# Per-head sums (key norm, bonus) as 64x64 matmuls over two PSUM banks, waits moved behind weight matmuls, group-norm squares pre-added on GpSimd

A Trainium2 kernel in raw Bass, reviewed for correctness before it was run.

## The reference

~~~python
import jax, jax.numpy as jnp
from jax import lax
import numpy as np
D_MODEL = 2048
BATCH = 1
SEQ = 256
DEPTH = 1
BRANCH_W = D_MODEL // 2
N_BRANCH = 3
RW_HEAD = 64
RW_HEADS = BRANCH_W // RW_HEAD
RW_DECAY_RANK = 64
RW_AAA_RANK = 64
RW_LN_EPS = 64e-5
RW_COLS = 4 * BRANCH_W + RW_DECAY_RANK + RW_AAA_RANK
SSD_HEAD = 64
SSD_HEADS = BRANCH_W // SSD_HEAD
SSD_GROUPS = 4
SSD_STATE = 128
SSD_CONV = 4
SSD_CHUNK = 128
SSD_XBC = BRANCH_W + 2 * SSD_GROUPS * SSD_STATE
SSD_COLS = BRANCH_W + SSD_XBC + SSD_HEADS
SSD_NORM_EPS = 1e-5
SC_CONV = 3
SC_COLS = 4 * BRANCH_W
GATE_COLS = N_BRANCH * D_MODEL
IN_COLS = RW_COLS + SSD_COLS + SC_COLS + GATE_COLS
NORM_EPS = 1e-6
kernel_name = "hybrid_rwkv7_mamba2_shortconv_gated_merge"
def rmsnorm(x, w, eps=NORM_EPS):
    x32 = x.astype(jnp.float32)
    y = x32 * lax.rsqrt(jnp.mean(x32 * x32, axis=-1, keepdims=True) + eps)
    return (y * w.astype(jnp.float32)).astype(x.dtype)
def causal_dwconv(x, w):
    k_width, ch = w.shape
    return lax.conv_general_dilated(
        x, w[:, None, :].astype(x.dtype), window_strides=(1,),
        padding=[(k_width - 1, 0)], dimension_numbers=('NWC', 'WIO', 'NWC'),
        feature_group_count=ch)
def token_shift(p, mu):
    prev = jnp.pad(p, ((0, 0), (1, 0), (0, 0)))[:, :-1]
    return p + mu * (prev - p)
def rwkv7_branch(pa, mu, w0, w2, a0, a2, k_k, k_a, r_k, ln_w, ln_b):
    bsz, seq, _ = pa.shape
    pa = token_shift(pa.astype(jnp.float32), mu)
    r, k, v, g, dw, da = jnp.split(
        pa, [BRANCH_W, 2 * BRANCH_W, 3 * BRANCH_W, 4 * BRANCH_W, 4 * BRANCH_W + RW_DECAY_RANK], axis=-1)
    log_w = -jax.nn.softplus(-(w0 + jnp.tanh(dw) @ w2)) - 0.5
    decay = jnp.exp(-jnp.exp(log_w))
    a = jax.nn.sigmoid(a0 + da @ a2)
    kk = k * k_k
    k = k * (1.0 + (a - 1.0) * k_a)
    heads = lambda t: t.reshape(bsz, seq, RW_HEADS, RW_HEAD)
    r, k, v, kk, a, decay = (heads(t) for t in (r, k, v, kk, a, decay))
    kh = kk / jnp.maximum(jnp.sqrt(jnp.sum(kk * kk, axis=-1, keepdims=True)), 1e-12)
    bvec = kh * a
    def step(s, inp):
        r_t, w_t, k_t, v_t, kh_t, b_t = inp
        sa = jnp.einsum('bhvk,bhk->bhv', s, kh_t)
        s = s * w_t[:, :, None, :] - sa[..., None] * b_t[:, :, None, :] + v_t[..., None] * k_t[:, :, None, :]
        return s, jnp.einsum('bhvk,bhk->bhv', s, r_t)
    tm = lambda t: jnp.moveaxis(t, 1, 0)
    s0 = jnp.zeros((bsz, RW_HEADS, RW_HEAD, RW_HEAD), jnp.float32)
    _, y = lax.scan(step, s0, (tm(r), tm(decay), tm(k), tm(v), tm(kh), tm(bvec)))
    y = jnp.moveaxis(y, 0, 1)
    mean = jnp.mean(y, axis=-1, keepdims=True)
    var = jnp.mean(jnp.square(y - mean), axis=-1, keepdims=True)
    yn = (y - mean) * lax.rsqrt(var + RW_LN_EPS)
    yn = yn * ln_w.reshape(RW_HEADS, RW_HEAD) + ln_b.reshape(RW_HEADS, RW_HEAD)
    bonus = jnp.sum(r * k * r_k, axis=-1, keepdims=True) * v
    return (yn + bonus).reshape(bsz, seq, BRANCH_W) * jax.nn.silu(g)
def ssd_chunked(xdt, da, bm, cm):
    bsz, seq, n_heads, hd = xdt.shape
    n_chunks = seq // SSD_CHUNK
    hpg = n_heads // SSD_GROUPS
    xc = xdt.reshape(bsz, n_chunks, SSD_CHUNK, SSD_GROUPS, hpg, hd)
    bc = bm.reshape(bsz, n_chunks, SSD_CHUNK, SSD_GROUPS, SSD_STATE)
    cc = cm.reshape(bsz, n_chunks, SSD_CHUNK, SSD_GROUPS, SSD_STATE)
    a_cs = jnp.cumsum(da.reshape(bsz, n_chunks, SSD_CHUNK, SSD_GROUPS, hpg).transpose(0, 1, 3, 4, 2), axis=-1)
    causal = jnp.tril(jnp.ones((SSD_CHUNK, SSD_CHUNK), dtype=bool))
    seg = jnp.exp(jnp.where(causal, a_cs[..., :, None] - a_cs[..., None, :], -jnp.inf))
    scores = jnp.einsum('bclgn,bcsgn->bcgls', cc, bc)
    y_diag = jnp.einsum('bcgjls,bcsgjp->bclgjp', scores[:, :, :, None] * seg, xc)
    decay_to_end = jnp.exp(a_cs[..., -1:] - a_cs)
    chunk_states = jnp.einsum('bclgn,bcgjl,bclgjp->bcgjpn', bc, decay_to_end, xc)
    chunk_decay = jnp.exp(a_cs[..., -1])
    def carry_state(s, inp):
        st, dec = inp
        return s * dec[..., None, None] + st, s
    s0 = jnp.zeros((bsz, SSD_GROUPS, hpg, hd, SSD_STATE), xc.dtype)
    _, s_in = lax.scan(carry_state, s0, (jnp.moveaxis(chunk_states, 1, 0), jnp.moveaxis(chunk_decay, 1, 0)))
    s_in = jnp.moveaxis(s_in, 0, 1)
    y_off = jnp.einsum('bclgn,bcgjpn,bcgjl->bclgjp', cc, s_in, jnp.exp(a_cs))
    return (y_diag + y_off).reshape(bsz, seq, n_heads, hd)
def mamba2_branch(pb, conv_w, conv_b, dt_bias, a_log, d_skip, norm_w):
    bsz, seq, _ = pb.shape
    z, xbc, dt = jnp.split(pb, [BRANCH_W, BRANCH_W + SSD_XBC], axis=-1)
    xbc = jax.nn.silu(causal_dwconv(xbc, conv_w) + conv_b)
    xs, bm, cm = jnp.split(xbc, [BRANCH_W, BRANCH_W + SSD_GROUPS * SSD_STATE], axis=-1)
    xs = xs.reshape(bsz, seq, SSD_HEADS, SSD_HEAD).astype(jnp.float32)
    bm = bm.reshape(bsz, seq, SSD_GROUPS, SSD_STATE).astype(jnp.float32)
    cm = cm.reshape(bsz, seq, SSD_GROUPS, SSD_STATE).astype(jnp.float32)
    dt = jax.nn.softplus(dt.astype(jnp.float32) + dt_bias)
    a = -jnp.exp(a_log.astype(jnp.float32))
    y = ssd_chunked(xs * dt[..., None], dt * a, bm, cm)
    y = y + d_skip[:, None] * xs
    y = y.reshape(bsz, seq, BRANCH_W) * jax.nn.silu(z.astype(jnp.float32))
    y = rmsnorm(y.reshape(bsz, seq, SSD_GROUPS, BRANCH_W // SSD_GROUPS),
                norm_w.reshape(SSD_GROUPS, BRANCH_W // SSD_GROUPS), SSD_NORM_EPS)
    return y.reshape(bsz, seq, BRANCH_W)
def short_conv_branch(pc, conv_w):
    bg, cg, xin, g = jnp.split(pc, 4, axis=-1)
    return bg * causal_dwconv(cg * xin, conv_w) * jax.nn.silu(g)
def setup_inputs(seed: int = 0) -> dict:
    key = jax.random.key(seed)
    ks = jax.random.split(key, 24)
    f32 = jnp.float32
    nrm = lambda k, shape, s: jax.random.normal(k, shape, f32) * s
    dt0 = jnp.exp(jax.random.uniform(ks[14], (DEPTH, SSD_HEADS), f32) * (np.log(0.1) - np.log(0.001)) + np.log(0.001))
    return {
        'x': nrm(ks[0], (BATCH, SEQ, D_MODEL), 1.0),
        'norm_w': 1.0 + nrm(ks[1], (DEPTH, D_MODEL), 0.05),
        'w_in': nrm(ks[2], (DEPTH, D_MODEL, IN_COLS), D_MODEL ** -0.5),
        'rw_mu': jax.random.uniform(ks[3], (DEPTH, RW_COLS), f32),
        'rw_w0': jax.random.uniform(ks[4], (DEPTH, BRANCH_W), f32, -6.0, 1.0),
        'rw_w2': nrm(ks[5], (DEPTH, RW_DECAY_RANK, BRANCH_W), 0.5 * RW_DECAY_RANK ** -0.5),
        'rw_a0': nrm(ks[6], (DEPTH, BRANCH_W), 0.5),
        'rw_a2': nrm(ks[7], (DEPTH, RW_AAA_RANK, BRANCH_W), 0.5 * RW_AAA_RANK ** -0.5),
        'rw_kk': 0.85 + nrm(ks[8], (DEPTH, BRANCH_W), 0.05),
        'rw_ka': 1.0 + nrm(ks[9], (DEPTH, BRANCH_W), 0.05),
        'rw_rk': nrm(ks[10], (DEPTH, RW_HEADS, RW_HEAD), 0.1),
        'rw_ln_w': 1.0 + nrm(ks[11], (DEPTH, BRANCH_W), 0.05),
        'rw_ln_b': nrm(ks[12], (DEPTH, BRANCH_W), 0.01),
        'ssd_conv_w': nrm(ks[13], (DEPTH, SSD_CONV, SSD_XBC), SSD_CONV ** -0.5),
        'ssd_conv_b': nrm(ks[15], (DEPTH, SSD_XBC), 0.01),
        'ssd_dt_bias': dt0 + jnp.log(-jnp.expm1(-dt0)),
        'ssd_a_log': jnp.log(jax.random.uniform(ks[16], (DEPTH, SSD_HEADS), f32, 1.0, 16.0)),
        'ssd_d': 1.0 + nrm(ks[17], (DEPTH, SSD_HEADS), 0.1),
        'ssd_norm_w': 1.0 + nrm(ks[18], (DEPTH, BRANCH_W), 0.05),
        'sc_conv_w': nrm(ks[19], (DEPTH, SC_CONV, BRANCH_W), SC_CONV ** -0.5),
        'w_branch': nrm(ks[20], (DEPTH, N_BRANCH, BRANCH_W, D_MODEL), BRANCH_W ** -0.5),
        'w_out': nrm(ks[21], (DEPTH, D_MODEL, D_MODEL), D_MODEL ** -0.5),
        'final_norm_w': 1.0 + nrm(ks[22], (D_MODEL,), 0.05),
    }
def reference(x, norm_w, w_in, rw_mu, rw_w0, rw_w2, rw_a0, rw_a2, rw_kk, rw_ka, rw_rk,
              rw_ln_w, rw_ln_b, ssd_conv_w, ssd_conv_b, ssd_dt_bias, ssd_a_log, ssd_d,
              ssd_norm_w, sc_conv_w, w_branch, w_out, final_norm_w):
    bsz, seq, _ = x.shape
    for l in range(DEPTH):
        h = rmsnorm(x, norm_w[l])
        p = h @ w_in[l]
        pa, pb, pc, pg = jnp.split(
            p, [RW_COLS, RW_COLS + SSD_COLS, RW_COLS + SSD_COLS + SC_COLS], axis=-1)
        oa = rwkv7_branch(pa, rw_mu[l], rw_w0[l], rw_w2[l], rw_a0[l], rw_a2[l], rw_kk[l],
                          rw_ka[l], rw_rk[l], rw_ln_w[l], rw_ln_b[l]).astype(x.dtype)
        ob = mamba2_branch(pb, ssd_conv_w[l], ssd_conv_b[l], ssd_dt_bias[l], ssd_a_log[l],
                           ssd_d[l], ssd_norm_w[l]).astype(x.dtype)
        oc = short_conv_branch(pc, sc_conv_w[l]).astype(x.dtype)
        o = jnp.stack([oa, ob, oc], axis=2)
        yb = jnp.einsum('btnw,nwd->btnd', o, w_branch[l])
        gates = jax.nn.sigmoid(pg.reshape(bsz, seq, N_BRANCH, D_MODEL))
        merged = jnp.sum(gates * yb, axis=2)
        x = x + merged @ w_out[l]
    return rmsnorm(x, final_norm_w)
_drawn_inputs = setup_inputs
def setup_inputs(seed=0):
    import zlib
    import numpy as np
    out = dict(_drawn_inputs(seed))
    spreads = {}
    factors = {'rw_w2': 8.0,
     'rw_kk': 28.144,
     'rw_ka': 4.437,
     'rw_ln_w': 5.436,
     'rw_ln_b': 41.175,
     'ssd_conv_b': 8.0,
     'ssd_d': 2.846,
     'ssd_norm_w': 3.939}
    for name, (base, spread) in spreads.items():
        noise = np.random.default_rng([zlib.crc32(name.encode()), seed]).standard_normal(out[name].shape)
        drawn = base * np.exp(spread * noise) if base else spread * noise
        out[name] = __import__('jax').numpy.asarray(drawn.astype(out[name].dtype))
    for name, factor in factors.items():
        out[name] = (out[name] * factor).astype(out[name].dtype)
    return out
~~~

## The kernel before

This version passed the check below.

Parts that the change does not touch are left out, as marked.

~~~python
from contextlib import ExitStack
import numpy as np
import concourse.bass as bass
from concourse import mybir
F32 = mybir.dt.float32
F32R = mybir.dt.float32r
ALU = mybir.AluOpType
ACT = mybir.ActivationFunctionType
AX = mybir.AxisListType
P = 128
D = 2048
T = 256
W = 1024
KT = D // P
CT = W // P
NG, NS = 4, 128
RW0 = 0
RANKS = 4 * W
SSD0 = RANKS + 128
DT0 = SSD0 + 2 * W + 2 * NG * NS
SC0 = DT0 + 16
GATE0 = SC0 + 4 * W
EXP_M_HALF = float(np.exp(-0.5))
RING = 4
KC = 4
CW = 256
OW = 512
OUT_BANK = (2, 0, 2, 0)
X_BANK = (4, 5, 6, 7, 0, 1)
BLK = 16
CL = 64
NC = T // CL
CPB = P // CL
MU, W0, A0, KK, KA, RK, LNW, LNB, NW, SNW = 0, 33, 41, 49, 57, 65, 73, 81, 89, 105
ROWS0 = 113
CVW, CVB, SCW = 128, 192, 208
ROWS1 = 104
PRE_STRIPS = 7
PRE = PRE_STRIPS * 4
ITER = 20
LAST = 12
MAIN_END = PRE + 7 * ITER + LAST
GATES = 12
GATE_Q = 8
GATE_END = MAIN_END + 3 * 4 * GATES
CHUNKS = GATE_END + 8 * 4
PRE_TILES = 2 * PRE_STRIPS
ITER_TILES = 10
LAST_TILES = 6
MAIN_TILES = PRE_TILES + 7 * ITER_TILES + LAST_TILES
SLOTS = 2 * ITER
AHEAD = 2
ORDER = (1, 0, 2, 3)
V_P1 = 18
V_ST = V_P1 + 6
V_XT = V_ST + 1
V_VAR = V_ST + NC
def build_program(nc, x, norm_w, w_in, rw_mu, rw_w0, rw_w2, rw_a0, rw_a2, rw_kk, rw_ka, rw_rk, rw_ln_w, rw_ln_b,
# ... lines 59 to 61 left out
    with ctx:
        def sb(name, shape, dt=F32):
            return ctx.enter_context(nc.sbuf_tensor(name, shape, dt))
        def sem(name):
            return ctx.enter_context(nc.semaphore(name))
# ... lines 67 to 170 left out
        acs_d = nc.dram_tensor("acs_rows", (CT, 2 * T), F32, kind="Internal").ap()
        ps = ctx.enter_context(nc.psum_tensor("ps", [P, 8, 512], F32))
        A, B, C, E = (ps[:, n, :] for n in range(4, 8))
# ... lines 174 to 180 left out
        BANKS = (0, 2, 0, 0, 2)
# ... lines 182 to 208 left out
        def _(sp):
# ... lines 210 to 241 left out
            def load_acs(j):
                sp.dma_start(acb[:].rearrange("p e t -> p (e t)"), acs_d[bass.ds(j, 1), :].broadcast_to([P, 2 * T])
                             ).then_inc(s["acb_in"], 16)
            def main(j, last):
                c = PRE + j * ITER
                strip(c, (SSD0 + W + j * P, SSD0 + j * P))
# ... lines 248 to 260 left out
                if not last:
                    strip(c + 12, cols, quarters=range(1, 4))
                    sp.wait_ge(s["lora_mm"], j + 1)
                    load_lora(j + 1)
                    sp.wait_ge(s["seg_ok"], j + 1)
# ... lines 266 to 304 left out
        @block.gpsimd
        def _(pool):
            gp = nc.gpsimd
            for t, v in ((ident[:], 0.0), (mask4, 1.0), (m16s, 1.0), (m16b, 1.0), (head1[:], 1.0),
# ... lines 309 to 311 left out
                gp.memset(t, v)
            gp.memset(eps3[:, 2:3], 1e-5).then_inc(s["const_z"], 1)
            pool.wait_ge(s["const_z"], 1)
            gp.affine_select(out=ident[:], in_=ident[:], compare_op=ALU.not_equal, fill=1.0, base=0,
                             pattern=[[-1, P]], channel_multiplier=1)
# ... lines 317 to 323 left out
            gp.affine_select(out=h1, in_=h1, compare_op=ALU.is_ge, fill=0.0, base=0,
                             pattern=[[-64, 2], [0, 64]], channel_multiplier=1).then_inc(s["const_z"], 1)
            pool.wait_ge(s["const_z"], 2)
            for m, n in ((mask4[:, 0, :], CPB), (mask4[:, 1, :], CPB), (m16s, 8), (m16b, 8)):
                v = m.rearrange("p (b u) -> p b u", b=n)
                gp.affine_select(out=v, in_=v, compare_op=ALU.is_ge, fill=0.0, base=0,
                                 pattern=[[-(P // n), n], [0, P // n]], channel_multiplier=1).then_inc(s["const_b"], 1)
            pool.wait_ge(s["const_b"], 4)
            v16 = m16b.rearrange("p (b u) -> p b u", b=8)
            gp.affine_select(out=v16, in_=v16, compare_op=ALU.is_ge, fill=0.0, base=BLK - 1,
                             pattern=[[BLK, 8], [0, BLK]], channel_multiplier=-1)
            gp.affine_select(out=h1, in_=h1, compare_op=ALU.is_ge, fill=0.0, base=63,
                             pattern=[[64, 2], [0, 64]], channel_multiplier=-1)
            gp.memset(restart[:].rearrange("p (c u) -> p c u", u=CL)[:, :, 0:1], 0.0).then_inc(s["const_m"], 1)
            def kk_unit(j):
                pool.wait_ge(s["kk_ok"], j + 1)
                pool.wait_ge(s["kk_rin"], j + 1)
                gp.tensor_tensor(kh, kk, krin, ALU.mult).then_inc(s["kh_ok"], 1)
            def main(j, last):
                pool.wait_ge(s["kh_ok"], j + 1)
                pool.wait_ge(s["sig_wa"], j + 1)
                gp.tensor_tensor(bv, kh, sga[:, 1, :], ALU.mult).then_inc(s["bv_ok"], 1)
                pool.wait_ge(tile_out, j * ITER_TILES + PRE_TILES + 6)
                gp.tensor_tensor(scx[:, 2:2 + T], scb[:, 1, :], scb[:, 2, :], ALU.mult).then_inc(s["sc_cx"], 1)
                if not last:
                    kk_unit(j + 1)
            pool.wait_ge(s["sc_mm"], NG)
            gp.memset(t64[:], 0.0).then_inc(s["pad_z"], 1)
            kk_unit(0)
            with gp.Fori(0, CT - 1) as j:
                main(j, False)
            main(CT - 1, True)
            pool.wait_ge(s["ob_ok"], CT)
            pool.wait_ge(s["oa_ok"], CT)
            for j in range(CT):
                last = gp.tensor_tensor(sqs[:, j, :], o[:, 1, j, :], o[:, 1, j, :], ALU.mult)
            last.then_inc(s["sq_ok"], 1)
        @block.scalar
        def _(act):
            sc = nc.scalar
            for r0, src in rows[:6]:
                act.dma_start(prow[r0 % P:r0 % P + src.shape[0], r0 // P, :], src).then_inc(prm_in, 16)
            act.wait_ge(s["const_z"], 1)
            sc.activation(rowst[:, 6:7], eps3[:, 0:1], ACT.Sqrt)
            act.wait_ge(first_x_in[0], 16)
            sc.activation(work[:, 0:D], xtok[:, 0, :], ACT.Square, accum_out=rowst[:, 0:1]).then_inc(s["x_sq"], 1)
            act.wait_ge(s["const_z"], 2)
            act.wait_ge(s["x_sq"], 1)
            sc.activation(rowst[:, 2:3], rowst[:, 0:1], ACT.Sqrt, scale=1.0 / D, bias=eps3[:, 0:1]).then_inc(s["x_rt"], 1)
            for h in range(2):
# ... lines 374 to 391 left out
            act.wait_ge(s["prm_ok"], 1)
            def low(strip, t, bank, dst):
                if t == 0:
                    act.wait_ge(tile_done, strip + 1)
                else:
                    act.wait_ge(chunk_used, strip * 4 + 4)
                sc.activation(dst, ps[:, bank + t, T:2 * T], ACT.Copy).then_inc(low_out, 1)
            def first_tap(ch, src, dst):
                sc.activation(dst, src[:, 0:T], ACT.Identity, scale=prm[:, bass.ds(ch + CVW, 1)],
                              bias=prm[:, bass.ds(ch + CVB, 1)]).then_inc(s["tap_ok"], 1)
            def low_shift(a, t, bank, strip):
                low(strip, t, bank, pq[:, ORDER[2 * a + t], 1:1 + T])
            def kept(j, w):
# ... lines 405 to 414 left out
            def kk_scale(j):
                act.wait_ge(s["shifted"], j * 4 + 1)
                sc.activation(ksq, sh[:, 1, :], ACT.Square, scale=prm[:, bass.ds(j + KK, 1)]).then_inc(s["kk_sq"], 1)
                sc.activation(kk, sh[:, 1, :], ACT.Copy, scale=prm[:, bass.ds(j + KK, 1)]).then_inc(s["kk_ok"], 1)
            def kk_root(j):
                act.wait_ge(s["kk_max"], j + 1)
                sc.activation(knrm, ksq, ACT.Sqrt).then_inc(s["kk_rt"], 1)
            def half_logits(j):
                act.wait_ge(s["lora_mm"], j + 1)
                sc.activation(tanhs[:, 0, :], A[:, 0:T], ACT.Tanh, scale=0.5, bias=halfb[:, bass.ds(j, 1)])
                sc.activation(tanhs[:, 1, :], C[:, 0:T], ACT.Tanh, scale=0.5,
# ... lines 426 to 489 left out
            def sigmoids(n, i, first=False):
                if first:
                    act.wait_ge(tile_out, MAIN_TILES)
                for b in range(2):
# ... lines 494 to 500 left out
                    sc.activation(sgt[:, b, :], ps[:, 2 + b, :], ACT.Sigmoid).then_inc(tile_out, 1)
            def main(j, last):
                base = PRE + j * ITER
                strip0 = PRE_STRIPS + j * 5
# ... lines 505 to 508 left out
                for t in range(2 * (LAST + GATES) if last else SLOTS):
# ... lines 510 to 531 left out
                    if t == 26:
                        act.wait_ge(s["bon_ok"], j + 1)
                        sc.activation(bon, bon, ACT.Identity, bias=prm[:, bass.ds(j + LNB, 1)]).then_inc(s["bon_b"], 1)
                        act.wait_ge(s["shifted"], j * 4 + 4)
                        sc.activation(s2g, sh[:, 3, :], ACT.Tanh, scale=0.5).then_inc(s["halved"], 1)
                    if t == 5:
                        act.wait_ge(s["tr_vk"], j + 1)
                        sc.activation(kdbd.rearrange("p b w n -> p b (w n)"), ps[:, 6:8, 0:T], ACT.Copy
                                      ).then_inc(s["kdbd_ok"], 1)
                    if t == 6:
                        def by_head(src):
                            return src.rearrange("p e (b n) -> p e b n", b=2)
                        sc.activation(vt.rearrange("p b e n -> p e b n"), by_head(ps[:, 6:8, T:T + P]), ACT.Copy)
                        sc.activation(xx4[:, :, 0:4:3, :].rearrange("p b e n -> p e b n"), by_head(ps[:, 6:8, T + P:2 * T]),
                                      ACT.Copy).then_inc(s["vt_ok"], 1)
                    if t == 8:
                        low(strip0, 0, BANKS[0], xp[:, 3:3 + T])
# ... lines 549 to 621 left out
                    if t == V_VAR + 1:
                        act.wait_ge(s["var_mm"], j + 1)
                        sc.activation(nrm[:, 0:P], C[:, 0:P], ACT.Sqrt, scale=1.0 / 64, bias=eps3[:, 1:2])
                        for e in range(2):
                            op = sc.activation(nrm[side(e), P:T], B[side(1 - e), P:T], ACT.Sqrt, scale=1.0 / 64,
                                               bias=eps3[side(e), 1:2])
                        op.then_inc(s["var_rt"], 1)
                    if t == 31 and not last:
                        low_shift(0, 0, BANKS[3], strip0 + 3)
# ... lines 631 to 646 left out
            for n in range(3):
                if n > 0:
# ... lines 649 to 651 left out
                    for half in range(2):
                        r = slice(4 * half, 4 * half + 4)
                        sc.activation(ohi[:, r, :], o[:, 2 - n, r, :], ACT.Copy).then_inc(s["osp_hi"], 1)
                def gates(i, tail=False, group_norm=False):
                    for y in range(GATES):
                        gate_split(n, i, y + AHEAD)
# ... lines 658 to 662 left out
                        if group_norm and y == 6:
                            for g in range(4):
                                act.wait_ge(s["gn_mm"], g + 1)
                                sc.activation(sqs[:, g, :], ps[:, 4 + g, 0:T], ACT.Sqrt, scale=1.0 / 256,
                                              bias=eps3[:, 2:3]).then_inc(s["gn_rt"], 1)
# ... lines 668 to 705 left out
        def _(dve):
# ... lines 707 to 709 left out
            def token_scale(b):
                dve.wait_ge(s["x_rt"], b + 1)
                v.reciprocal(rowst[:, 4 + b:5 + b], rowst[:, 2 + b:3 + b]).then_inc(s["x_rs"], 1)
                dve.wait_ge(s["x_rs"], b + 1)
                ts(rdiag[:, b, :], ident[:], rowst[:, 4 + b:5 + b], None, ALU.mult).then_inc(s["x_n"], 1)
            dve.wait_ge(s["const_z"], 2)
            token_scale(0)
# ... lines 717 to 731 left out
            def split_lo(c, slot, width=CW):
                dve.wait_ge(hi_done, c + 1)
                tt(wlo[:, slot, :, 0:width], raw[:, slot, :, 0:width], whi[:, slot, :, 0:width].bitcast(F32),
                   ALU.subtract).then_inc(lo_done, 1)
            def fold(n, bank, dst, rows=P, half=None):
                dve.wait_ge(low_out, n + 1)
                tt(dst, ps[0:rows, bank, 0:T], dst if half is None else half, ALU.add).then_inc(tile_out, 1)
            def fold_shift(j, w, bank):
                fold(PRE_TILES + j * ITER_TILES - 4 + ORDER[w], bank, pq[:, w, 1:1 + T])
            def conv(done, at, ch, src, dst):
# ... lines 742 to 748 left out
            for k in range(KT):
                dve.wait_ge(s["h_hi"], k + 1)
                stt(hlo[:, k, :], ps[:, X_BANK[k % 6], 0:T], prm[:, NW + k:NW + k + 1], hhi[:, k, :].bitcast(F32),
                    ALU.mult, ALU.subtract).then_inc(s["h_lo"], 1)
                if k in (3, 7, 11):
                    split_lo(1 + k // 4, 1 + k // 4, P + 16)
            ts(omm[:], prm[:, MU:MU + 33], -1.0, 1.0, ALU.mult, ALU.add)
            ts(halfb[:], prm[:, W0:W0 + 16], 0.5, None, ALU.mult).then_inc(s["prm_d"], 1)
            def shift(j, w):
                dve.wait_ge(s["qq_ok"], j * 4 + 2 + ORDER[w])
                stt(sh[:, w, :], pq[:, w, 0:T], prm[:, bass.ds(j + (MU + w * CT), 1)], qq[:, w, :], ALU.mult, ALU.add
                    ).then_inc(s["shifted"], 1)
            def kk_floor(j):
                dve.wait_ge(s["kk_mm"], j + 1)
                ts(ksq, B[:, 0:T], 1e-24, None, ALU.max).then_inc(s["kk_max"], 1)
            def kk_recip(j):
                dve.wait_ge(s["kk_rt"], j + 1)
                v.reciprocal(krin, knrm).then_inc(s["kk_rin"], 1)
            def decays(j):
                dve.wait_ge(s["sig_wa"], j + 1)
                v.tensor_tensor_scan(ls, restart[:], sga[:, 0, :], 0.0, ALU.mult, ALU.add).then_inc(s["cum"], 1)
            for c in range(PRE):
                n = c + AHEAD
                if c == 25:
                    shift(0, 1)
                    shift(0, 0)
                if c == 27:
                    kk_floor(0)
                    kk_recip(0)
                    decays(0)
                if n >= RING:
                    split_lo(n, n % RING)
                if c == 4:
                    fold(0, 2, pq[:, 0, 1:1 + T])
                    fold(1, 3, dts[:, 0, :], 16)
                    dve.wait_ge(s["qq_ok"], 1)
                    stt(lshift, pq[:, 0, 0:T], prm[:, MU + 32:MU + 33], qq[:, 0, :], ALU.mult, ALU.add
                        ).then_inc(s["ranks_sh"], 1)
                    dve.wait_ge(tile_out, 2)
                    stt(dts[:, 1, :], dts[:, 0, :], -1.0, dts[:, 0, :], ALU.mult, ALU.max).then_inc(s["dt_v"], 1)
                if c % 4 == 0 and 8 <= c <= 20:
                    for t in range(2):
# ... lines 791 to 811 left out
                if c == 23:
                    dve.wait_ge(s["dt_e"], 1)
                    ts(dts[:, 3, :], dts[:, 2, :], 1.0, None, ALU.add).then_inc(s["dt_v"], 1)
                    dve.wait_ge(s["dt_v"], 2)
                    stt(dts[:, 1, :], dts[:, 3, :], -1.0, dts[:, 2, :], ALU.add, ALU.subtract).then_inc(s["dt_v"], 1)
# ... lines 817 to 823 left out
                    dve.wait_ge(s["dt_v"], 6)
                    stt(dts[:, 5, :], dts[:, 0, :], 0.0, dts[:, 1, :], ALU.max, ALU.add).then_inc(s["dt_v"], 1)
                    dve.wait_ge(s["dt_v"], 7)
                    dve.wait_ge(s["dt_ae"], 1)
                    ts(dts[:, 3, :], dts[:, 5, :], dtc[:, 2:3], -1.0, ALU.mult, ALU.mult).then_inc(s["dt_v"], 1)
                    dve.wait_ge(s["dt_v"], 8)
                    v.tensor_tensor_scan(acs[:], ones[0:16, 0:1].broadcast_to([16, T]), dts[:, 3, :], 0.0,
# ... lines 831 to 849 left out
            def main(j, last):
# ... lines 851 to 855 left out
                def scores():
# ... lines 857 to 863 left out
                    for e in range(2):
                        tt(s4[:, e:4:2, :], ps[:, 4 + e, :].rearrange("p (b n) -> p b n", b=2),
                           mask64[:].rearrange("p a t -> p (a t)").unsqueeze(1).broadcast_to([P, 2, 4 * CL]), ALU.mult
                           ).then_inc(s["score_ok"], 1)
                def solve_step(k):
                    r = 7 - k
# ... lines 870 to 893 left out
                for t in range(2 * (LAST + GATES) if last else SLOTS):
# ... lines 895 to 898 left out
                    if t == 0:
                        dve.wait_ge(s["kh_ok"], j + 1)
                        ts(k2, sga[:, 1, :], -1.0, col(KA), ALU.add, ALU.mult).then_inc(s["ka_t"], 1)
                        dve.wait_ge(s["ka_t"], j + 1)
                        stt(k2, k2, 1.0, sh[:, 1, :], ALU.add, ALU.mult).then_inc(s["k2_ok"], 1)
                    if t == 1:
                        dve.wait_ge(s["exps"], j + 1)
# ... lines 906 to 924 left out
                    if t == 17:
                        dve.wait_ge(s["t_in"], j * 64 + 64)
                        tt(tx.rearrange("p q w (h u) -> p (q w) h u", h=2),
                           tb[:].rearrange("p q w u -> p (q w) u").unsqueeze(2).broadcast_to([P, 8, 2, BLK]),
                           par[:].unsqueeze(1).broadcast_to([P, 8, 2, BLK]), ALU.mult).then_inc(s["tx_ok"], 1)
                    if t == 17:
                        dve.wait_ge(tile_out, nt + 1)
                        dve.wait_ge(s["tap_ok"], j + 9)
                        conv(s["x_s"], j * 3, j, xp, cv)
                    if t == V_P1 + 1:
                        dve.wait_ge(s["p1_mm"], j + 1)
                        tt(p1, B[:, 0:P].rearrange("p (q n) -> p q n", q=4), id32[:].unsqueeze(1).broadcast_to([P, 4, 32]),
                           ALU.add).then_inc(s["p1_ok"], 1)
                        dve.wait_ge(s["rk_mm"], j + 1)
                        tt(bon, E[:, T:2 * T], sh[:, 2, :], ALU.mult).then_inc(s["bon_ok"], 1)
                    if t == V_P1 + 1:
                        dve.wait_ge(s["d_mm"], j + 1)
                        dve.wait_ge(s["pad_z"], 1)
                        for i in (1, 3):
                            op = block_at(v.tensor_copy, i)
                        op.then_inc(s["t64_ok"], 1)
                    if t == V_P1 + 5:
                        fold(nt + 4, BANKS[2], scb[:, 2, :])
                        fold(nt + 5, BANKS[2] + 1, scb[:, 3, :])
                        for b in range(2):
                            dve.wait_ge(s["nm_mm"], j * 2 + b + 1)
                            if b == 1:
# ... lines 952 to 979 left out
                    if t == 8:
                        fold(nt, BANKS[0], xp[:, 3:3 + T])
                        fold(nt + 1, BANKS[0] + 1, zp[:, 0, :])
                        stt(bon, sh[:, 0, :], col(RK), k2, ALU.mult, ALU.mult).then_inc(s["rk_ok"], 1)
                    if t == 20:
                        fold(nt + 2, BANKS[1], scb[:, 0, :])
# ... lines 986 to 1027 left out
                    if t == V_VAR + 1:
                        dve.wait_ge(s["yb_mm"], j + 1)
                        dve.wait_ge(s["sc_f"], j + 1)
                        stt(cv, xs2, dskh[:, bass.ds(j, 1)], E[:, T:2 * T], ALU.mult, ALU.add).then_inc(s["ob_d"], 1)
                        dve.wait_ge(s["ob_d"], j + 1)
                        dve.wait_ge(s["z2_ok"], j + 1)
                        stt(o[:, 1, bass.ds(j, 1), :], cv.unsqueeze(1), 0.5, zp[:, 1:2, :], ALU.mult, ALU.mult
# ... lines 1035 to 1038 left out
                        dve.wait_ge(s["oc_hi"], j + 1)
                        tt(olo[:, bass.ds(j, 1), :], scf.unsqueeze(1), ohi[:, bass.ds(j, 1), :].bitcast(F32),
                           ALU.subtract).then_inc(s["oc_ok"], 1)
                    if t == 31 and not last:
                        shift(j + 1, 1)
                    if t == 32 and not last:
                        fold_shift(j + 1, 0, BANKS[3] + 1)
                    if t == 32:
                        dve.wait_ge(s["var_rt"], j + 1)
                        v.reciprocal(rin, nrm).then_inc(s["ln_v"], 1)
                    if t == 33 and not last:
                        shift(j + 1, 0)
                        kk_floor(j + 1)
                    if t == 34:
                        dve.wait_ge(s["ln_v"], j * 3 + 1)
                        tt(yo, yc, rin, ALU.mult).then_inc(s["ln_v"], 1)
                        dve.wait_ge(s["ln_v"], j * 3 + 2)
                        dve.wait_ge(s["bon_b"], j + 1)
                        stt(yo, yo, col(LNW), bon, ALU.mult, ALU.add).then_inc(s["ln_v"], 1)
                        dve.wait_ge(s["ln_v"], j * 3 + 3)
                        stt(o[:, 0, bass.ds(j, 1), :], yo.unsqueeze(1), 0.5, s2g.unsqueeze(1), ALU.mult, ALU.mult
                            ).then_inc(s["oa_ok"], 1)
                    if t == 35 and not last:
                        kk_recip(j + 1)
                        decays(j + 1)
# ... lines 1064 to 1072 left out
            for n in range(3):
                if n > 0:
                    for half in range(2):
                        r = slice(4 * half, 4 * half + 4)
                        dve.wait_ge(s["osp_hi"], 2 * (n - 1) + half + 1)
                        tt(olo[:, r, :], o[:, 2 - n, r, :], ohi[:, r, :].bitcast(F32), ALU.subtract
                           ).then_inc(s["osp_lo"], 1)
                def gates(i, tail=False, group_norm=False):
                    for y in range(GATES):
                        gate_split(n, i, y + AHEAD)
                        if tail and y in (9, 10):
                            split_merged(y - 9)
                        if group_norm and 8 <= y:
                            g = y - 8
                            dve.wait_ge(s["gn_rt"], g + 1)
                            v.reciprocal(sqs[:, 4 + g, :], sqs[:, g, :]).then_inc(s["gn_r"], 1)
                            dve.wait_ge(s["gn_r"], g + 1)
                            for t in range(2):
# ... lines 1091 to 1103 left out
            def outs(i, tail):
# ... lines 1105 to 1124 left out
                def scaled(b, q):
                    part = z[:, b, q * OW:(q + 1) * OW]
                    ts(part, part, rowst[:, 4 + b:5 + b], None, ALU.mult).then_inc(s["f_ok"], 1)
                if not tail:
                    residual(0)
# ... lines 1130 to 1148 left out
        def _(pe):
# ... lines 1150 to 1166 left out
            pe.wait_ge(s["prm_ok"], 1)
            def triple(bank, rows, wcol, slot, k, kt, first, last, ready=lambda: None):
                mm(ps[0:rows, bank, :], whi[:, slot, k, wcol], hx[:, kt].rearrange("p a t -> p (a t)"), start=first, stop=False,
                   skip_group_check=True)
                ready()
                return mm(ps[0:rows, bank, 0:T], wlo[:, slot, k, wcol], hhi[:, kt, :], start=False, stop=last,
                          skip_group_check=True)
            def half_chunk(c, slot, q, t, bank, ready=lambda: None):
                if t == 0:
                    pe.wait_ge(lo_done, c + 1)
                for k in range(KC):
                    kt = q * KC + k
                    op = triple(bank + t, P, slice(t * P, t * P + P), slot, k, kt, kt == 0, kt == 4 * KC - 1,
                                ready if k == KC - 1 else lambda: None)
                if q == 3 and t == 0:
                    op.then_inc(tile_done, 1)
                if t == 1:
                    op.then_inc(chunk_used, 1)
            def norm_and_logits(j):
                pe.wait_ge(s["kk_sq"], j + 1)
                mm(B[:, 0:T], head1[:], ksq, start=True, stop=True).then_inc(s["kk_mm"], 1)
                pe.wait_ge(lora_in, j * 32 + 32)
                mm(A[:, 0:T], lorat[0:64, 0, :], lr[0:64, :], start=True, stop=True)
                mm(C[:, 0:T], lorat[64:128, 1, :], lr[64:128, :], start=True, stop=True).then_inc(s["lora_mm"], 1)
            for c in range(PRE):
                strip, q = c // 4, c % 4
                if strip == 0:
                    pe.wait_ge(lo_done, c + 1)
                    for k in range(KC):
                        kt = c * KC + k
                        pe.wait_ge(s["h_lo"], kt + 1)
                        for t, width in ((0, P), (1, 16)):
                            op = triple(2 + t, width, slice(t * P, t * P + width), c, k, kt, kt == 0, kt == KT - 1)
# ... lines 1200 to 1214 left out
                        bg, cg = bc[:, g, :], bc[:, NG + g, :]
                        mm(ps[:, 4 + g, 0:T], bg[:, 0:P], cg, start=True, stop=True)
                        mm(ps[:, 4 + g, T:384], bg[:, P:T], cg[:, P:T], start=True, stop=True).then_inc(s["sc_mm"], 1)
                if c == 25:
                    pe.wait_ge(s["acs_ok"], 1)
                    pe.wait_ge(s["scm_ok"], 4)
                    for w, src in enumerate((acs[:], dts[:, 5, :])):
                        for b in range(2):
                            op = tr(E[:, (2 * w + b) * 16:(2 * w + b + 1) * 16], src[:, b * P:(b + 1) * P], ident[0:16, 0:16])
                    op.then_inc(s["dt_tr"], 1)
                    pe.wait_ge(s["lr_ok"], 1)
                    pe.wait_ge(s["const_o"], 2)
                    norm_and_logits(0)
            def gate_half(n, i, y, b, first=False):
                c = i * GATES + (MAIN_END + n * 4 * GATES + y)
                slot = (MAIN_END + n * 4 * GATES + y) % RING
                g = 8 * n + i * 2 + b
                gate = y < GATE_Q
                if y == 0 and first:
                    pe.wait_ge(tile_out, MAIN_TILES - 2)
                elif y == 0:
                    pe.wait_ge(tile_out, g + (MAIN_TILES - 1))
                if y == GATE_Q and first:
                    pe.wait_ge(tile_out, MAIN_TILES)
                    pe.wait_ge(s["oc_ok"], CT)
# ... lines 1240 to 1266 left out
            def main(j, last):
# ... lines 1268 to 1270 left out
                def scores():
                    for b in range(2):
                        for m, src in ((0, kd), (1, bd)):
                            for e in range(2):
                                r = side(e)
                                for c in range(CPB):
                                    u = slice(CL * c, CL * c + CL)
                                    at = b * T + m * P
                                    op = mm(ps[u, 4 + e, at:at + P].rearrange("p (w t) -> p w t", w=2),
                                            src[r, b * P + CL * c:b * P + CL * c + CL], kr[r, b, :, u], start=True, stop=True)
                    op.then_inc(s["score_mm"], 1)
                def ready_behind(t):
                    if t == V_VAR:
                        pe.wait_ge(s["ysq_ok"], j + 1)
                    if t == V_P1 + 1:
                        pe.wait_ge(s["p1_ok"], j + 1)
                    if t == V_P1 + 2:
                        pe.wait_ge(s["t1_ok"], j + 1)
                        pe.wait_ge(s["xv_ok"], j + 1)
                    if t == V_P1 + 3:
                        pe.wait_ge(s["g_ok"], j + 1)
                        pe.wait_ge(s["t64_ok"], j * 2 + 2)
                    if t == V_P1 + 4:
                        pe.wait_ge(s["h_ok"], j + 1)
                    if t == V_P1 + 5:
                        pe.wait_ge(s["uw_ok"], j + 1)
                        pe.wait_ge(s["bon_ok"], j + 1)
                def outputs(q):
                    for c in range(CPB):
                        for f in range(2):
                            mm(ps[side(f), 4 + c, q * 64:q * 64 + 64], uw[side(c), 2 * (q % 2) + q // 2, side(f)],
                               s4[side(c), q, 3 * CL:4 * CL], start=q == 0, stop=False, skip_group_check=True)
                def transition(b, bank, col):
                    for e in range(2):
                        for c in range(CPB):
# ... lines 1306 to 1310 left out
                            op = mm(ps[side(1 - e), bank + c, col + e * 64:col + e * 64 + 64], vt[side(c), b, e, :],
                                    kdbd[side(c), b, 0, side(e)], start=False, stop=True, skip_group_check=True)
                    return op
                for t in range(2 * (LAST + GATES) if last else SLOTS):
                    if last and t // 2 >= LAST:
                        gate_half(0, 0, t // 2 - LAST, t % 2, first=True)
                    else:
                        c, a = t // 2, t // 8
                        if t % 8 < 2:
                            pe.wait_ge(tile_out, free[a] + t % 2)
                        half_chunk(base + c, c % RING, c % 4, t % 2, BANKS[a], lambda: ready_behind(t))
                    if t == 33 and not last:
                        pe.wait_ge(s["var_rt"], j + 1)
                        norm_and_logits(j + 1)
                    if t == 4:
                        pe.wait_ge(s["prod_ok"], j + 1)
                        pe.wait_ge(s["shifted"], j * 4 + 3)
                        for b in range(2):
                            tr(ps[:, 6 + b, 0:P], kd[:, b * P:(b + 1) * P], ident[:])
                            tr(ps[:, 6 + b, P:2 * P], bd[:, b * P:(b + 1) * P], ident[:])
                        scores()
                        for b in range(2):
                            for w, right in enumerate((centre, ident)):
                                for c in range(CPB):
                                    for e in range(2):
                                        r = side(e)
                                        left = kr[r, b, 0, side(c)] if w else sh[r, 2, b * P + CL * c:b * P + CL * c + CL]
                                        op = mm(ps[side(c ^ e if w else c), 6 + e, T + P * w + 64 * b:T + P * w + 64 * b + 64],
                                                left, right[r, r], start=True, stop=True)
                        op.then_inc(s["tr_vk"], 1)
                    if t == V_P1:
                        pe.wait_ge(s["rk_ok"], j + 1)
                        pe.wait_ge(s["kdbd_ok"], j + 1)
                        pe.wait_ge(s["vt_ok"], j + 1)
                        pe.wait_ge(s["score_ok"], j * 2 + 2)
                        pe.wait_ge(s["tx_ok"], j + 1)
                        mm(E[:, T:2 * T], head1[:], bon, start=True, stop=True).then_inc(s["rk_mm"], 1)
                        for b in range(2):
                            for c in range(CPB):
                                for e in range(2):
                                    r = side(c)
                                    op = mm(ps[side(c ^ e), 6 + e, b * 64:b * 64 + 64], s4[r, 2 * b + e, 0:CL],
                                            vt[r, b, e, :], start=True, stop=True)
                        op.then_inc(s["xv_mm"], 1)
                        for q in range(4):
                            for i in range(4):
                                r = slice(32 * i, 32 * i + 32)
                                op = mm(B[r, 32 * q:32 * q + 32], s4[r, q, 2 * CL + 32 * (i % 2):2 * CL + 32 * (i % 2) + 32], tx[r, q, 1, :],
                                        start=True, stop=True)
# ... lines 1360 to 1447 left out
                                    skip_group_check=True)
                        op.then_inc(s["yb_mm"], 1)
            with pe.Fori(0, CT - 1) as j:
                main(j, False)
            main(CT - 1, True)
            for n in range(3):
                def gates(i, tail=False, group_norm=False):
                    for y in range(GATES):
                        for b in range(2):
                            gate_half(n, i, y, b)
                        if tail and y < 2:
                            merged_by_channel(y)
                        if group_norm and 1 <= y <= 4:
                            g = y - 1
                            pe.wait_ge(s["sq_ok"], 1)
                            mm(ps[:, 4 + g, 0:T], ones[:], sqs[:, 2 * g, :], start=True, stop=False)
                            mm(ps[:, 4 + g, 0:T], ones[:], sqs[:, 2 * g + 1, :], start=False, stop=True
                               ).then_inc(s["gn_mm"], 1)
                    if tail:
                        merged_by_channel(2)
                if n == 0:
                    gates(1, group_norm=True)
                with pe.Fori(2 if n == 0 else 0, 3) as i:
                    gates(i)
                gates(3, tail=n == 2)
            def outs(i):
                order = [(y, b) for y in range(8) for b in range(2)]
                if i == 3:
                    order[13], order[14] = order[14], order[13]
                for y, b in order:
# ... lines 1478 to 1503 left out
NAMES = ["x", "norm_w", "w_in", "rw_mu", "rw_w0", "rw_w2", "rw_a0", "rw_a2", "rw_kk", "rw_ka", "rw_rk", "rw_ln_w",
         "rw_ln_b", "ssd_conv_w", "ssd_conv_b", "ssd_dt_bias", "ssd_a_log", "ssd_d", "ssd_norm_w", "sc_conv_w",
         "w_branch", "w_out", "final_norm_w"]
def kernel(**inputs):
# ... lines 1508 to 1511 left out
    for name in NAMES:
        a = np.ascontiguousarray(inputs[name])
        arrays[f"in_{name}"] = a
        args.append(nc.dram_tensor(f"in_{name}", a.shape, mybir.dt.from_np(a.dtype), kind="ExternalInput").ap())
    args.append(nc.dram_tensor("out_y", (1, T, D), F32, kind="ExternalOutput").ap())
# ... lines 1517 to 1520 left out
~~~

## The change

The change shortens the tensor engine's work outside the weight stream. The two block-diagonal `head1` products, the key norm and the bonus, become four 64x64 matmuls each, spread over the quadrants of the array and two PSUM banks so that they can overlap, and the vector engine reads the second half back with its sides swapped. Waits that stood after a half chunk move into `ready_behind`, so the last weight matmul covers them. GpSimd adds the group-norm squares in pairs, which leaves one matmul per group instead of two.

~~~diff
--- before.py
+++ after.py
@@ -357,8 +357,10 @@
             pool.wait_ge(s["oa_ok"], CT)
             for j in range(CT):
                 last = gp.tensor_tensor(sqs[:, j, :], o[:, 1, j, :], o[:, 1, j, :], ALU.mult)
             last.then_inc(s["sq_ok"], 1)
+            pool.wait_ge(s["sq_ok"], 1)
+            gp.tensor_tensor(sqs[:, 0:8:2, :], sqs[:, 0:8:2, :], sqs[:, 1:8:2, :], ALU.add).then_inc(s["sq_ok"], 1)
         @block.scalar
         def _(act):
             sc = nc.scalar
             for r0, src in rows[:6]:
@@ -757,11 +759,14 @@
             def shift(j, w):
                 dve.wait_ge(s["qq_ok"], j * 4 + 2 + ORDER[w])
                 stt(sh[:, w, :], pq[:, w, 0:T], prm[:, bass.ds(j + (MU + w * CT), 1)], qq[:, w, :], ALU.mult, ALU.add
                     ).then_inc(s["shifted"], 1)
-            def kk_floor(j):
+            def kk_floor(j, bank):
                 dve.wait_ge(s["kk_mm"], j + 1)
-                ts(ksq, B[:, 0:T], 1e-24, None, ALU.max).then_inc(s["kk_max"], 1)
+                ts(ksq[:, 0:P], B[:, 0:P], 1e-24, None, ALU.max)
+                for e in range(2):
+                    op = ts(ksq[side(e), P:T], ps[side(1 - e), bank, P:T], 1e-24, None, ALU.max)
+                op.then_inc(s["kk_max"], 1)
             def kk_recip(j):
                 dve.wait_ge(s["kk_rt"], j + 1)
                 v.reciprocal(krin, knrm).then_inc(s["kk_rin"], 1)
             def decays(j):
@@ -772,9 +777,10 @@
                 if c == 25:
                     shift(0, 1)
                     shift(0, 0)
                 if c == 27:
-                    kk_floor(0)
+                    dve.wait_ge(s["lora_mm"], 1)
+                    kk_floor(0, 6)
                     kk_recip(0)
                     decays(0)
                 if n >= RING:
                     split_lo(n, n % RING)
@@ -935,9 +941,12 @@
                         dve.wait_ge(s["p1_mm"], j + 1)
                         tt(p1, B[:, 0:P].rearrange("p (q n) -> p q n", q=4), id32[:].unsqueeze(1).broadcast_to([P, 4, 32]),
                            ALU.add).then_inc(s["p1_ok"], 1)
                         dve.wait_ge(s["rk_mm"], j + 1)
-                        tt(bon, E[:, T:2 * T], sh[:, 2, :], ALU.mult).then_inc(s["bon_ok"], 1)
+                        tt(bon[:, 0:P], C[:, T:T + P], sh[:, 2, 0:P], ALU.mult)
+                        for e in range(2):
+                            op = tt(bon[side(e), P:T], E[side(1 - e), T + P:2 * T], sh[side(e), 2, P:T], ALU.mult)
+                        op.then_inc(s["bon_ok"], 1)
                     if t == V_P1 + 1:
                         dve.wait_ge(s["d_mm"], j + 1)
                         dve.wait_ge(s["pad_z"], 1)
                         for i in (1, 3):
@@ -1047,9 +1056,9 @@
                         dve.wait_ge(s["var_rt"], j + 1)
                         v.reciprocal(rin, nrm).then_inc(s["ln_v"], 1)
                     if t == 33 and not last:
                         shift(j + 1, 0)
-                        kk_floor(j + 1)
+                        kk_floor(j + 1, 7)
                     if t == 34:
                         dve.wait_ge(s["ln_v"], j * 3 + 1)
                         tt(yo, yc, rin, ALU.mult).then_inc(s["ln_v"], 1)
                         dve.wait_ge(s["ln_v"], j * 3 + 2)
@@ -1181,11 +1190,14 @@
                 if q == 3 and t == 0:
                     op.then_inc(tile_done, 1)
                 if t == 1:
                     op.then_inc(chunk_used, 1)
-            def norm_and_logits(j):
-                pe.wait_ge(s["kk_sq"], j + 1)
-                mm(B[:, 0:T], head1[:], ksq, start=True, stop=True).then_inc(s["kk_mm"], 1)
+            def norm_and_logits(j, bank):
+                for h in range(2):
+                    for e in range(2):
+                        op = mm(ps[side(e ^ h), bank if h else 5, h * P:h * P + P], head1[side(e), side(e)],
+                                ksq[side(e), h * P:h * P + P], start=True, stop=True)
+                op.then_inc(s["kk_mm"], 1)
                 pe.wait_ge(lora_in, j * 32 + 32)
                 mm(A[:, 0:T], lorat[0:64, 0, :], lr[0:64, :], start=True, stop=True)
                 mm(C[:, 0:T], lorat[64:128, 1, :], lr[64:128, :], start=True, stop=True).then_inc(s["lora_mm"], 1)
             for c in range(PRE):
@@ -1223,9 +1235,10 @@
                             op = tr(E[:, (2 * w + b) * 16:(2 * w + b + 1) * 16], src[:, b * P:(b + 1) * P], ident[0:16, 0:16])
                     op.then_inc(s["dt_tr"], 1)
                     pe.wait_ge(s["lr_ok"], 1)
                     pe.wait_ge(s["const_o"], 2)
-                    norm_and_logits(0)
+                    pe.wait_ge(s["kk_sq"], 1)
+                    norm_and_logits(0, 6)
             def gate_half(n, i, y, b, first=False):
                 c = i * GATES + (MAIN_END + n * 4 * GATES + y)
                 slot = (MAIN_END + n * 4 * GATES + y) % RING
                 g = 8 * n + i * 2 + b
@@ -1279,10 +1292,20 @@
                                     op = mm(ps[u, 4 + e, at:at + P].rearrange("p (w t) -> p w t", w=2),
                                             src[r, b * P + CL * c:b * P + CL * c + CL], kr[r, b, :, u], start=True, stop=True)
                     op.then_inc(s["score_mm"], 1)
                 def ready_behind(t):
+                    if t == V_P1:
+                        pe.wait_ge(s["rk_ok"], j + 1)
+                        pe.wait_ge(s["kdbd_ok"], j + 1)
+                        pe.wait_ge(s["vt_ok"], j + 1)
+                        pe.wait_ge(s["score_ok"], j * 2 + 2)
+                        pe.wait_ge(s["tx_ok"], j + 1)
                     if t == V_VAR:
                         pe.wait_ge(s["ysq_ok"], j + 1)
+                    if t == 33 and not last:
+                        pe.wait_ge(s["kk_sq"], j + 2)
+                        pe.wait_ge(s["var_rt"], j + 1)
+                        pe.wait_ge(s["ob_d"], j + 1)
                     if t == V_P1 + 1:
                         pe.wait_ge(s["p1_ok"], j + 1)
                     if t == V_P1 + 2:
                         pe.wait_ge(s["t1_ok"], j + 1)
@@ -1319,10 +1342,9 @@
                         if t % 8 < 2:
                             pe.wait_ge(tile_out, free[a] + t % 2)
                         half_chunk(base + c, c % RING, c % 4, t % 2, BANKS[a], lambda: ready_behind(t))
                     if t == 33 and not last:
-                        pe.wait_ge(s["var_rt"], j + 1)
-                        norm_and_logits(j + 1)
+                        norm_and_logits(j + 1, 7)
                     if t == 4:
                         pe.wait_ge(s["prod_ok"], j + 1)
                         pe.wait_ge(s["shifted"], j * 4 + 3)
                         for b in range(2):
@@ -1338,14 +1360,13 @@
                                         op = mm(ps[side(c ^ e if w else c), 6 + e, T + P * w + 64 * b:T + P * w + 64 * b + 64],
                                                 left, right[r, r], start=True, stop=True)
                         op.then_inc(s["tr_vk"], 1)
                     if t == V_P1:
-                        pe.wait_ge(s["rk_ok"], j + 1)
-                        pe.wait_ge(s["kdbd_ok"], j + 1)
-                        pe.wait_ge(s["vt_ok"], j + 1)
-                        pe.wait_ge(s["score_ok"], j * 2 + 2)
-                        pe.wait_ge(s["tx_ok"], j + 1)
-                        mm(E[:, T:2 * T], head1[:], bon, start=True, stop=True).then_inc(s["rk_mm"], 1)
+                        for h in range(2):
+                            for e in range(2):
+                                op = mm(ps[side(e ^ h), 6 + h, T + h * P:T + h * P + P], head1[side(e), side(e)],
+                                        bon[side(e), h * P:h * P + P], start=True, stop=True)
+                        op.then_inc(s["rk_mm"], 1)
                         for b in range(2):
                             for c in range(CPB):
                                 for e in range(2):
                                     r = side(c)
@@ -1456,14 +1477,12 @@
                         for b in range(2):
                             gate_half(n, i, y, b)
                         if tail and y < 2:
                             merged_by_channel(y)
-                        if group_norm and 1 <= y <= 4:
-                            g = y - 1
-                            pe.wait_ge(s["sq_ok"], 1)
-                            mm(ps[:, 4 + g, 0:T], ones[:], sqs[:, 2 * g, :], start=True, stop=False)
-                            mm(ps[:, 4 + g, 0:T], ones[:], sqs[:, 2 * g + 1, :], start=False, stop=True
-                               ).then_inc(s["gn_mm"], 1)
+                        if group_norm and y == 1:
+                            pe.wait_ge(s["sq_ok"], 2)
+                            for g in range(4):
+                                mm(ps[:, 4 + g, 0:T], ones[:], sqs[:, 2 * g, :], start=True, stop=True).then_inc(s["gn_mm"], 1)
                     if tail:
                         merged_by_channel(2)
                 if n == 0:
                     gates(1, group_norm=True)
~~~

## The check

The check is the build for the chip, then a run in the instruction-level simulator with its race detector on. The run must end, and the outputs must be finite and agree with the reference within bounds. The ways it can end:

A. it passes
B. a data race: two accesses to the same memory (SBUF, PSUM or DRAM) that nothing orders, a PSUM bank conflict among them
C. a semaphore race: a wait that different increments can meet, or an increment or clear that is not ordered with a wait and can change what the wait sees
D. deadlock or hang: instructions wait on each other for ever, whether the build finds the cycle, the simulator stops, or the run times out
E. NaN or inf turns up in an output or on the way
F. wrong values: finite, but they differ from the reference by more than the check allows
G. a read of memory that was never written or still holds another tile's data, or an access out of bounds
H. the build refuses the kernel: no space, an operand or instruction that the hardware rules do not allow, or a check of the builder such as low-precision accumulation
I. the chip stops the program with an error

## The review, before the run

**Key norm, first trip (least trusted).** The banks come from `A, B, C, E = (ps[:, n, :] for n in range(4, 8))`, so C is bank 6. The prologue calls `norm_and_logits(0, 6)`. For h=1 it writes `ps[side(e ^ h), 6, 128:256]`, which is C columns 128 to 255 on all partitions.

The same function then issues `mm(C[:, 0:T], lorat[64:128, 1, :], lr[64:128, :], start=True, stop=True)`. T is 256, so this overwrites columns 0 to 255, including the norms just written.

The vector engine runs `dve.wait_ge(s["lora_mm"], 1)` before `kk_floor(0, 6)`. It therefore always reads after the overwrite. The wait keeps its read from meeting the PE write in bank 6, but it also guarantees that the data are gone. No PE/DVE race remains to be reported, because the accesses are ordered, only in the wrong order.

**What the numbers do.** For j=0 and tokens 128 to 255, `ksq` becomes max(logit, 1e-24) instead of a sum of squares. These logits are `da @ a2` without bias, centred on zero, so about half are negative and clamp to 1e-24. The root is 1e-12 and `krin` is 1e12. `rw_kk` is about 24, so `kh` reaches about 1e13 and `bv` a similar size.

Score entries kh·b reach about 1e26. The 16-row triangular solve multiplies such entries, and two factors give 1e52 against fp32's 3.4e38. Infinities follow, then inf−inf or inf·0 gives NaN. `yo` and `o[:, 0, 0, :]` carry it into the branch matmul, and `w_out` spreads it over whole output rows. No clamp is visible on that path.

**Key norm, later trips.** `norm_and_logits(j + 1, 7)` uses E columns 128 to 255, which the logits do not touch. `var_rt` orders ACT's read of B before the new write to bank 5. `ob_d` orders DVE's read of E before the write to bank 7. The swapped read `ps[side(1 - e), bank, P:T]` matches the output side e^1. These trips look right.

**A second suspicion in bank 6.** ACT's `half_logits(0)` reads C after `lora_mm`, and so now does DVE. If ACT runs `kk_root(0)` first, `kk_max` orders the two. That order is in lines not shown, so a read-read bank conflict is possible.

**Bonus.** The outputs are C[:, 256:384] and E[:, 384:512], and the reads match, swap included. Earlier readers of banks 6 and 7 are covered by `kdbd_ok` and `vt_ok`. DVE waits for `p1_mm`, which follows the `xv` matmuls. From V_P1+3 on, `t64_ok` at j*2+2 includes DVE's increment, which comes after the bonus in program order. A hidden write to bank 6 at V_P1+1 or V_P1+2 is the remaining doubt.

**Moved waits.** At t=18 the matmul held back carries no increment, and 18 < 24, so `half_chunk` runs in the last trip too. At t=33 the held matmul increments `chunk_used` for chunk 16. With `RING` 4 and `AHEAD` 2, that slot is next wanted by chunk 20, split around t=36. `kk_sq` for j+1 depends on strip 3, finished by t=31. `kk_sq` is j+2 on trip j, which counts correctly. No cycle found.

**Group norm.** `sq_ok` goes to 1, Pool waits for it and adds in place, then it goes to 2, which PE awaits. Each matmul reads `sqs[:, 2g]`; ACT writes `sqs[:, g]` only after `gn_mm` reaches g+1. DVE's write of slot 4 at y=8 is far behind the matmuls, now all at y=1, through the chunk ring. Safe.

**Accumulation flags and build rules.** Every new matmul is a single start/stop product, and start clears written-bits, not data. Tile positions are 0 or 64. `head1` is block-diagonal ones, so its 64x64 diagonal blocks are all ones. DVE's two-input bonus takes one PSUM and one SBUF operand with different start partitions; the SBUF-only partition rule does not reach it.

Chances: A 4%, B 14%, C 1%, D 3%, E 62%, F 12%, G 1%, H 3%, I 0%.

Forecast: E

## The result

The version produced NaN or inf.

~~~text
NonfiniteError: lots has 32 nonfinite elements, 12.5%
~~~

## The repair

A later version passed the same check. Against the failing version:

~~~diff
--- before.py
+++ after.py
@@ -758,19 +758,19 @@
             ts(halfb[:], prm[:, W0:W0 + 16], 0.5, None, ALU.mult).then_inc(s["prm_d"], 1)
             def shift(j, w):
                 dve.wait_ge(s["qq_ok"], j * 4 + 2 + ORDER[w])
                 stt(sh[:, w, :], pq[:, w, 0:T], prm[:, bass.ds(j + (MU + w * CT), 1)], qq[:, w, :], ALU.mult, ALU.add
                     ).then_inc(s["shifted"], 1)
             def kk_floor(j, bank):
                 dve.wait_ge(s["kk_mm"], j + 1)
                 ts(ksq[:, 0:P], B[:, 0:P], 1e-24, None, ALU.max)
                 for e in range(2):
-                    op = ts(ksq[side(e), P:T], ps[side(1 - e), bank, P:T], 1e-24, None, ALU.max)
+                    op = ts(ksq[side(e), P:T], ps[side(1 - e), bank, T:T + P], 1e-24, None, ALU.max)
                 op.then_inc(s["kk_max"], 1)
             def kk_recip(j):
                 dve.wait_ge(s["kk_rt"], j + 1)
                 v.reciprocal(krin, knrm).then_inc(s["kk_rin"], 1)
             def decays(j):
                 dve.wait_ge(s["sig_wa"], j + 1)
                 v.tensor_tensor_scan(ls, restart[:], sga[:, 0, :], 0.0, ALU.mult, ALU.add).then_inc(s["cum"], 1)
             for c in range(PRE):
                 n = c + AHEAD
@@ -1188,19 +1188,19 @@
                     op = triple(bank + t, P, slice(t * P, t * P + P), slot, k, kt, kt == 0, kt == 4 * KC - 1,
                                 ready if k == KC - 1 else lambda: None)
                 if q == 3 and t == 0:
                     op.then_inc(tile_done, 1)
                 if t == 1:
                     op.then_inc(chunk_used, 1)
             def norm_and_logits(j, bank):
                 for h in range(2):
                     for e in range(2):
-                        op = mm(ps[side(e ^ h), bank if h else 5, h * P:h * P + P], head1[side(e), side(e)],
+                        op = mm(ps[side(e ^ h), bank if h else 5, h * T:h * T + P], head1[side(e), side(e)],
                                 ksq[side(e), h * P:h * P + P], start=True, stop=True)
                 op.then_inc(s["kk_mm"], 1)
                 pe.wait_ge(lora_in, j * 32 + 32)
                 mm(A[:, 0:T], lorat[0:64, 0, :], lr[0:64, :], start=True, stop=True)
                 mm(C[:, 0:T], lorat[64:128, 1, :], lr[64:128, :], start=True, stop=True).then_inc(s["lora_mm"], 1)
             for c in range(PRE):
                 strip, q = c // 4, c % 4
                 if strip == 0:
                     pe.wait_ge(lo_done, c + 1)
~~~

## Which parts matter

Each of these was run through the same check:

- only the part of the repair at lines 767 to 767 (from `op = ts(ksq[side(e), P:T], ps[side(1 - e), bank, P:T], 1e-24, None, AL`) of the failing version: produced NaN or inf, as before
- only the part of the repair at lines 1197 to 1197 (from `op = mm(ps[side(e ^ h), bank if h else 5, h * P:h * P + P], head1[side`) of the failing version: produced NaN or inf, as before

## Why

**The fault.** Two products share columns of one PSUM bank inside one function. `A, B, C, E = (ps[:, n, :] for n in range(4, 8))` makes C bank 6. The prologue calls `norm_and_logits(0, 6)`. For h=1 the output is `ps[side(e ^ h), bank if h else 5, h * P:h * P + P]`, which is bank 6, columns 128 to 255, on all 128 partitions. Those are the key norms of tokens 128 to 255.

The function then issues `mm(C[:, 0:T], lorat[64:128, 1, :], lr[64:128, :], start=True, stop=True)`. T is 256, so columns 0 to 255 of bank 6 receive logits, and the norms are replaced.

**The order of events.** The tensor engine writes the norms, increments `kk_mm`, writes the logits and increments `lora_mm`. The vector engine passes `dve.wait_ge(s["lora_mm"], 1)` before `kk_floor(0, 6)`. Its read of `ps[side(1 - e), bank, P:T]` therefore always comes after the overwrite. The accesses are ordered, so there is no race to report, but the data are the wrong ones.

**The arithmetic.** `ksq` for those tokens becomes max(logit, 1e-24). A sum of squares is never negative, but a logit can be. A negative one clamps to 1e-24, `knrm` becomes 1e-12 and `krin` 1e12. `rw_kk` is about 24, so `kh` can reach about 1e13, and `bv` follows it. A product of one `kh` and one `bv` entry is near 1e26. Multiplying two such scores passes fp32's 3.4e38, and infinities and then NaN can follow.

The message names `lots`, with 32 nonfinite elements at 12.5%, hence 256 elements in all. No tensor of that name stands in the printed lines, and most of the triangular solve is left out. Where the first overflow happens is not settled.

Later trips call `norm_and_logits(j + 1, 7)`. Bank 7 is E, which the logits do not touch, so the overwrite belongs to the j=0 norms only.

**The repair.** The write moves to `h * T:h * T + P` and the read to `T:T + P`. For h=1 both are columns 256 to 383, which the logit matmul does not write. Its `start=True` clears written-bits in the bank but leaves the data. For h=0 nothing changes.

The two lines are one change, and each alone still gave NaN or inf. With the write alone moved, the vector engine still reads columns 128 to 255, which hold logits on the first trip. With the read alone moved, the j=0 norms are still overwritten. That first read then finds older contents of columns 256 to 383, whose last writer in the printed prologue is `mm(ps[:, 4 + g, T:384], ...)` at g=2.

The repair is a cure: the reader now gets the values that the norm matmuls wrote. In later trips the norms now land on columns of E that the vector engine reads in `stt(cv, xs2, dskh[:, bass.ds(j, 1)], E[:, T:2 * T], ...)`. That read increments `ob_d`, and `pe.wait_ge(s["ob_d"], j + 1)` at t == 33 already waits for it.

The bonus product, the moved waits and the group-norm addition are unchanged in the version that passed. They have no part in this failure.

## On a chip

The fault would do the same harm on a chip: the Trainium skill's TensorE page says matmuls start and complete in program order, and its PSUM page says a `first_mm` matmul overwrites the elements it writes. The logits would replace the norms on every run, with no bank collision between these matmuls and the vector engine's read, because a semaphore orders that read. No chip run is shown.

## The review in hindsight

The review named the cause and the letter. The deciding step was to turn names into column ranges: "which is C columns 128 to 255 on all partitions", set against `C[:, 0:T]` with T = 256 a few lines below. The second was to notice that the wait on `lora_mm` fixes the order the wrong way round, which moved the forecast from a race to wrong data. It then carried a negative logit through the floor, root and reciprocal, which separated nonfinite values from merely wrong ones.

Its prediction that NaN spreads "over whole output rows" was not borne out or refuted: the message names `lots`, with 32 elements. Its doubts about a read-read conflict in bank 6 and a hidden write around V_P1+1 were not reported by the check. The version that passed keeps those lines and the same bank 6.

## What to carry to other kernels

When a matmul output moves to another PSUM bank, write down the bank and column range of every other matmul in the same function, with aliases resolved and for each value of the bank argument. A semaphore wait that makes a reader safe from a conflict can also place it after the write that destroys its data, and a race detector has nothing to report then. Check which write is the last one before the read. Change the writer's and the reader's columns together: here either one alone still failed.
